# A change to a kernel

A Trainium2 kernel in raw Bass. Each change is traced through the code before it is run; then its result is given, and at the end why.

## The inputs

From the reference program:

~~~python
D_MODEL = 1024
BATCH = 1
SEQ = 1024
DEPTH = 1
DEC_BATCH = 8
DEC_SEQ = 4
PAST_LEN = 4096
PAGE_SIZE = 128
A_HEADS = 8
A_KV_HEADS = 2
A_HEAD_DIM = 64
IDX_HEADS = 4
IDX_DIM = 64
TOPK_MAX = 256
B_HEADS = 4
B_HEAD_DIM = 64
MEM_TOKENS = 256
MEM_HEADS = 4
MEM_HEAD_DIM = 128
D_FF = 2816
CONV_W = 3
NUM_BUCKETS = 32
MAX_DISTANCE = 128
Q_BLOCK = 128
EPS = 1e-6
A_Q = A_HEADS * A_HEAD_DIM
A_KV = A_KV_HEADS * A_HEAD_DIM
IDX_Q = IDX_HEADS * IDX_DIM
B_QK = B_HEADS * 2 * B_HEAD_DIM
B_V = B_HEADS * 2 * B_HEAD_DIM
GROUP_WIDTHS = (A_Q, A_KV, A_KV, IDX_Q, IDX_DIM, IDX_HEADS, B_QK, B_QK, B_V)
D_IN = sum(GROUP_WIDTHS)
MIX_WIDTH = A_Q + B_V
N_BIAS_HEADS = A_HEADS + B_HEADS
MEM_W = MEM_HEADS * MEM_HEAD_DIM
kernel_name = 'hybrid_dsa_diffattn_decoder_step'
~~~

The reference program's inputs, by name, type and shape:

~~~text
x_prompt: float32 [1, 1024, 1024]
x_sample: float32 [8, 4, 1024]
mem_prompt: float32 [1, 256, 1024]
cache_a_k: float32 [1, 320, 128, 2, 64]
cache_a_v: float32 [1, 320, 128, 2, 64]
cache_idx_k: float32 [1, 320, 128, 64]
cache_b_k: float32 [1, 320, 128, 4, 2, 64]
cache_b_v: float32 [1, 320, 128, 4, 128]
cache_mem_k: float32 [1, 8, 256, 4, 128]
cache_mem_v: float32 [1, 8, 256, 4, 128]
state_ffn_conv: float32 [1, 8, 2, 2816]
page_table: int32 [8, 32]
rel_bias: float32 [32, 12]
norm_mix: float32 [1, 1024]
w_in: float32 [1, 1024, 2628]
a_q_norm: float32 [1, 64]
a_k_norm: float32 [1, 64]
b_q_norm: float32 [1, 64]
b_k_norm: float32 [1, 64]
diff_lambda: float32 [1, 4, 64]
diff_subln: float32 [1, 128]
w_out: float32 [1, 1024, 1024]
norm_mem_x: float32 [1, 1024]
norm_mem_src: float32 [1, 1024]
w_mem_q: float32 [1, 1024, 512]
w_mem_kv: float32 [1, 1024, 1024]
mem_q_norm: float32 [1, 128]
mem_k_norm: float32 [1, 128]
w_mem_o: float32 [1, 512, 1024]
norm_ffn: float32 [1, 1024]
w_up: float32 [1, 1024, 2816]
w_gate: float32 [1, 1024, 2816]
ffn_conv_w: float32 [1, 3, 2816]
ffn_conv_b: float32 [1, 2816]
w_down: float32 [1, 2816, 1024]
~~~

## The kernel

This version passes the check below. Parts that the changes do not touch are left out, as marked.

~~~python
import math
from contextlib import ExitStack
import numpy as np
import concourse.bass as bass
from concourse import mybir
F32 = mybir.dt.float32
BF16 = mybir.dt.bfloat16
I32 = mybir.dt.int32
ACT = mybir.ActivationFunctionType
ALU = mybir.AluOpType
AX = mybir.AxisListType
P = 128
D = 1024
KC = D // P
SEQ = 1024
NB = SEQ // P
DEC_B, DEC_T = 8, 4
NS = DEC_B * DEC_T
NT = NB + 1
# ... lines 20 to 22 left out
TOPK = 256
A_H, A_KV, B_H, HD, IDX_H = 8, 2, 4, 64, 4
MEM, MEM_H, MEM_D = 256, 4, 128
# ... lines 26 to 101 left out
        self.eng, self.sem, self.n = eng, sem, 0
# ... lines 103 to 111 left out
class Stage:
    def __init__(self, nc, ctx, name):
        self.nc, self.ctx, self.name = nc, ctx, name
    def sb(self, n, shape, dt=F32):
        return self.ctx.enter_context(self.nc.sbuf_tensor(f"{self.name}_{n}", shape, dt))
# ... lines 117 to 126 left out
            for s in Stage.ended:
                pool.sem_clear(s)
    Stage.ended.clear()
COL = {}
_n = 0
for _name, _k in (("norm_mix", KC), ("norm_mem_x", KC), ("norm_mem_src", KC), ("norm_ffn", KC),
                  ("a_q", 1), ("b_q", 1), ("mem_q", 1), ("conv_b", FT), ("conv_w", 3 * FT)):
# ... lines 134 to 143 stand in the diff
    with ExitStack() as ctx:
        S = Stage(nc, ctx, "setup")
        M.const_setup = S.sb("const", [P, io["consts"].shape[1] - M.const.shape[1]])
        rows = S.sb("rows", [NCOL, P])
        rb32 = S.sb("rb32", [NBUCKET, 12])
        rb4 = S.sb("rb4", [P, 12])
        rbw = S.sb("rbw", [NBUCKET + 1, 12, P])
# ... lines 151 to 166 left out
        with nc.Block() as block:
            @block.sync
            def _(sp):
# ... lines 170 to 178 left out
                def rowload(name, src, k):
                    load(rows[COL[name]:COL[name] + k, :], src.rearrange("(k p) -> k p", p=P))
                rowload("norm_mix", io["norm_mix"][0], KC)
                rowload("norm_mem_x", io["norm_mem_x"][0], KC)
                rowload("norm_mem_src", io["norm_mem_src"][0], KC)
                rowload("norm_ffn", io["norm_ffn"][0], KC)
                for e in range(2):
                    load(rows[COL["a_q"]:COL["a_q"] + 1, 64 * e:64 * e + 64], io["a_q_norm"][:])
                    load(rows[COL["b_q"]:COL["b_q"] + 1, 64 * e:64 * e + 64], io["b_q_norm"][:])
                load(rows[COL["mem_q"]:COL["mem_q"] + 1, :], io["mem_q_norm"][:])
                rowload("conv_b", io["ffn_conv_b"][0], FT)
                load(rows[COL["conv_w"]:COL["conv_w"] + 3 * FT, :],
# ... lines 191 to 202 left out
            def _(act):
                load_x(act, io, M)
                for h in range(12):
                    act.wait_ge(bias_mm, h + 1)
                    nc.scalar.copy(toe[:, h, :], M.PS[:, h % 4, 0:3 * P]).then_inc(bias_cp, 1)
# ... lines 208 to 210 left out
            def _(dve):
# ... lines 212 to 236 left out
                nc.vector.tensor_reduce(lam2[:], lamw[:], axis=AX.X, op=ALU.add).then_inc(dve_ready, 1)
                dve.wait_ge(lam_exp, 1)
                link(nc.vector.tensor_tensor(lam[:], lam2e[:, 0:1], lam2e[:, 1:2], ALU.subtract))
                link(nc.vector.tensor_scalar(M.neg_lam[:], lam[:], LAM0, -1.0, ALU.add, ALU.mult))
                link(nc.vector.tensor_scalar(M.branch_coef[:], K("branch")[:, 1:2], M.neg_lam[:], None, ALU.mult))
                link(nc.vector.tensor_tensor(M.branch_coef[:], M.branch_coef[:], K("branch")[:, 0:1], ALU.add))
                link(nc.vector.tensor_scalar(M.gain_sub[:], M.gain_sub[:], 1.0 - LAM0, None, ALU.mult))
                link(nc.vector.tensor_copy(pt_f[:], pt_i[:]))
                for n, rk, table in (("b", RKB, M.gather_b), ("a", RKA, M.gather_a), ("i", RKI, M.gather_i)):
# ... lines 246 to 248 left out
                    for i in range(1, rk):
                        link(nc.vector.scalar_tensor_tensor(ix, pages[:, :, i], K(f"page_{n}")[:, i:i + 1], ix,
                                                            ALU.mult, ALU.add))
                    link(nc.vector.tensor_scalar(ix, ix, float(PAGE // rk), K(f"sub_{n}"), ALU.mult, ALU.add))
# ... lines 253 to 255 left out
                for n in ("a_q", "b_q"):
                    link(nc.vector.tensor_scalar(M.cols[:, COL[n]:COL[n] + 1], M.cols[:, COL[n]:COL[n] + 1],
                                                 HD ** -0.5, None, ALU.mult))
                dve.wait_ge(samp_mm, 1)
                for k in range(2):
                    link(nc.vector.tensor_copy(M.bias_s[:, k, :], M.PS[:, 5 + k, 0:P]))
                    for g in range(2):
                        link(nc.vector.tensor_tensor(M.bias_new[:, k, g, :], M.PS[:, 5 + k, P:P + NS],
                                                     K(f"new_mask{g}"), ALU.add))
# ... lines 265 to 279 left out
def norm_transpose_stage(nc, M, K, name, X, tiles, out, col, wait_x=None):
    with ExitStack() as ctx:
        S = Stage(nc, ctx, name)
        junk = M.PS[:, 6:8, :].rearrange("p b n -> p (b n)")
        ss = S.sb("ss", [P, NT])
        ms = S.sb("ms", [P, NT])
        rstd = S.sb("rstd", [P, NT])
# ... lines 287 to 289 left out
        with nc.Block() as block:
            @block.scalar
            def _(act):
                for t in tiles:
# ... lines 294 to 298 left out
                    nc.scalar.activation(junk[0:n, :], X[0:n, t, :], ACT.Square,
                                         accum_out=ss[0:n, t:t + 1]).then_inc(sq_done, 1)
            @block.gpsimd
            def _(pool):
                for t in tiles:
                    n = rows_of(t)
                    pool.wait_ge(sq_done, t + 1)
                    nc.gpsimd.tensor_scalar(ms[0:n, t:t + 1], ss[0:n, t:t + 1], 1.0 / D, EPS,
                                            ALU.mult, ALU.add).then_inc(ms_done, 1)
# ... lines 308 to 311 left out
            def _(dve):
                def evacuate(t):
                    n = rows_of(t)
                    dve.wait_ge(tr_done, t + 1)
                    for b in range(2):
                        last = nc.vector.tensor_tensor(
                            out[:, 4 * b:4 * b + 4, t * P:t * P + n],
                            M.PS[:, 2 * (t % 2) + b, 0:4 * n].rearrange("p (c n) -> p c n", c=4),
                            M.cols[:, col + 4 * b:col + 4 * b + 4].unsqueeze(2).to_broadcast([P, 4, n]), ALU.mult)
                    last.then_inc(evac_done, 1)
# ... lines 322 to 342 left out
def projection_stage(nc, M, K, name, XT, kc, tiles, w_dram, chunks, w=None, sq=None, beside=None):
    steps = [(j, t) for j in range(len(chunks)) for t in tiles]
# ... lines 345 to 347 left out
    normed = lambda s: count(s, lambda c: c.norm is not None)
# ... lines 349 to 352 left out
    with ExitStack() as ctx:
# ... lines 354 to 359 left out
        M.nat, M.kd = nat, kd
# ... lines 361 to 368 left out
        mm_done, act_done, ss_done, ms_done, rstd_done, nat_done, nat_mul, tr_done, evac_done = (
            S.sem(n) for n in ("mm_done", "act_done", "ss_done", "ms_done", "rstd_done", "nat_done",
                               "nat_mul", "tr_done", "evac_done"))
        side = beside(S, evac_done) if beside else None
        def wait_nat(eng, s):
            c = chunks[steps[s][0]]
            if c.norm:
                eng.wait_ge(nat_mul, normed(s + 1))
            if c.gains:
                eng.wait_ge(nat_done, count(s + 1, lambda c: c.gains is not None))
        with nc.Block() as block:
            @block.sync
            def _(sp):
                def load(j):
                    if j >= 2:
                        sp.wait_ge(mm_done, (j - 1) * T)
                    c = chunks[j]
                    if j == 0:
                        for x, first in enumerate(w_first):
                            sp.dma_start(w[:, 0, 2 * x:2 * x + 2, 0:c.width],
                                         w_dram[2 * x * P:(2 * x + 2) * P, c.off:c.off + c.width]
                                         .rearrange("(k p) n -> p k n", p=P)).then_inc(first, 16)
# ... lines 391 to 408 left out
            def _(pe):
# ... lines 410 to 424 left out
                for s, (j, t) in enumerate(steps):
# ... lines 426 to 428 left out
                    if s >= 3:
                        pe.wait_ge(act_done, s - 2)
                        if normed(s - 2):
                            pe.wait_ge(nat_mul, normed(s - 2))
# ... lines 433 to 438 left out
                    last.then_inc(mm_done, 1)
# ... lines 440 to 446 left out
            def _(act):
                def evacuate(s):
                    j, t = steps[s]
                    c = chunks[j]
                    if c.sources is None:
                        return
                    k = turned(s)
                    act.wait_ge(tr_done, k + 1)
                    for dst, src, gain in c.targets(t, rows_of(t), M.PS[:, 4 + k % 2, :]):
                        if gain is None:
                            last = nc.scalar.copy(dst, src)
                        else:
                            last = nc.scalar.activation(dst, src, ACT.Copy, scale=gain)
                    last.then_inc(evac_done, 1)
                for s, (j, t) in enumerate(steps):
                    c, n = chunks[j], rows_of(t)
                    act.wait_ge(mm_done, s + 1)
                    ps = M.PS[0:n, s % 3, :]
                    last = None
                    if c.norm:
                        if s >= 2 and normed(s - 1):
                            act.wait_ge(ss_done, normed(s - 1))
# ... lines 469 to 484 left out
            def _(pool):
                k = 0
                for s, (j, t) in enumerate(steps):
# ... lines 488 to 493 left out
                    nc.gpsimd.tensor_scalar(ms[0:n, s % 2, 0:h], ss[0:n, s % 2, 0:h], 1.0 / c.norm[1], EPS,
                                            ALU.mult, ALU.add).then_inc(ms_done, 1)
# ... lines 496 to 499 left out
            def _(dve):
                def sums(s, k):
# ... lines 502 to 505 left out
                    nc.vector.tensor_reduce(ss[0:n, s % 2, 0:cols // hd],
                                            sq[0:n, s % 2, 0:cols].rearrange("p (h d) -> p h d", d=hd),
                                            axis=AX.X, op=ALU.add).then_inc(ss_done, 1)
# ... lines 509 to 551 left out
class BlockScores:
    def __init__(self, nc, M, K, S, evac_done, step0):
        self.nc, self.M, self.K = nc, M, K
# ... lines 555 to 565 left out
        nc, M = self.nc, self.M
# ... lines 567 to 576 left out
    def act(self, eng, s):
        if not self.piece(s):
            return
        nc, M = self.nc, self.M
        n, i, k, a, b = self.piece(s)
        eng.wait_ge(self.i_done, n + 1)
        for y in range(2):
            if n:
                eng.wait_ge(self.used, 2 * n - 1 + y)
            nc.scalar.activation(self.relu[:, y, 0:b - a], M.PS[:, 6 + y, 0:b - a], ACT.Relu,
                                 scale=HD ** -0.5 * IDX_H ** -0.5).then_inc(self.relu_done, 1)
# ... lines 588 to 590 left out
        nc, M = self.nc, self.M
# ... lines 592 to 615 left out
        self.first = TOPK // P
# ... lines 617 to 620 left out
        self.steps = self.search()
# ... lines 622 to 788 left out
        last = nc.tensor.matmul(out[:, a:b], K("ident"), bias[:, a + o:b + o], start=False, stop=True,
                                skip_group_check=True)
    return last
def prompt_differential_stage(nc, io, M, K):
# ... lines 793 to 809 left out
    with ExitStack() as ctx:
# ... lines 811 to 830 left out
        with nc.Block() as block:
# ... lines 832 to 888 left out
            def _(act):
# ... lines 890 to 900 left out
                for what, n in order:
                    for x, blocks in enumerate(groups(what, n)):
# ... lines 903 to 912 left out
                        nc.scalar.copy(dst, src).then_inc(pt_ready, 1)
# ... lines 914 to 925 left out
            def _(pool):
                for n in range(N):
                    x = slice(n % 2, n % 2 + 1)
                    pool.wait_ge(o_sq, n + 1)
                    nc.gpsimd.tensor_scalar(oms[:, x], oss[:, x], 1.0 / (2 * HD), eps[:, x], ALU.mult,
                                            ALU.add).then_inc(o_ms, 1)
# ... lines 932 to 936 left out
            def _(dve):
# ... lines 938 to 954 left out
                for n, (i, h) in enumerate(heads):
# ... lines 956 to 965 left out
                    nc.vector.scalar_tensor_tensor(comb[:, n % 2, 0:nk], p1, r, p0, ALU.mult,
                                                   ALU.add).then_inc(comb_done, 1)
# ... lines 968 to 975 left out
    steps, n = [], 0
# ... lines 977 to 982 left out
def prompt_selective(nc, M, K, S):
    steps = selective_steps()
    first, mask_at = TOPK // P, M.top.at
# ... lines 986 to 1046 left out
    def turned(eng, copy, n, i, e):
        for x in range(1 if i < 4 else 2):
            k0, k1 = 4 * x, min(4 * x + 4, i + 1)
            eng.wait_ge(t_done[e], turned_before(n) + x + 1)
            copy(pt[:, e, k0:k1, :], slot(e, k0 * P, k1 * P).rearrange("p (k q) -> p k q", q=P)).then_inc(pt_done[e], 1)
# ... lines 1052 to 1132 left out
class Walk:
# ... lines 1134 to 1138 left out
        self.steps = []
# ... lines 1140 to 1160 left out
    def first(self, n):
# ... lines 1162 to 1173 left out
        return sum(not self.first(m) for m in range(n))
# ... lines 1175 to 1180 left out
def sample_attention(nc, io, M, K, S):
    walk = Walk()
    chunks, steps, fill = walk.chunks, walk.steps, walk.fill
# ... lines 1184 to 1211 left out
    cut = S.sb("cut", [P, 2])
# ... lines 1213 to 1222 left out
    def pool(eng):
# ... lines 1224 to 1260 left out
        nc.gpsimd.tensor_scalar(oms[:], oss[:], 1.0 / (2 * HD), EPS, ALU.mult, ALU.add).then_inc(o_ms, 1)
# ... lines 1262 to 1270 left out
    def pe(eng):
# ... lines 1272 to 1276 left out
        def index(n_i, h, g, a4):
            for j in range(4):
                eng.wait_ge(loaded[0][4 * g + j], 16 * (h + 1))
                t = bank(("i", h, g, a4, j))
                for q in range(4):
                    a = 4 * a4 + q
                    last = nc.tensor.transpose(t[:, q * P:(q + 1) * P], kv[:, 4 * g + j, a * P:(a + 1) * P], K("ident"))
                last.then_inc(t_full, 1)
            eng.wait_ge(t_read, fill["i", h, g, a4, 3] + 1)
            if n_i:
                eng.wait_ge(relu_done, n_i)
            else:
                eng.wait_ge(w_ready, 1)
            if h and g == 0 and a4 == 0:
                eng.wait_ge(sc_done, h)
            for e in range(2):
                s = slice(64 * e, 64 * e + 64)
                for j in range(4):
                    last = nc.tensor.matmul(M.PS[32 * j:32 * j + 32, L0 + e, :], M.QBI[s, 4 * g + j, :],
                                            kt[s, j, 0:CH], start=True, stop=True)
            last.then_inc(i_done, 1)
# ... lines 1298 to 1400 left out
        def outputs(n):
# ... lines 1402 to 1406 left out
            if n and walk.first(n):
                eng.wait_ge(mixed, walk.news.index(n - 1) + 1)
# ... lines 1409 to 1448 left out
    def act(eng):
        def turned(key, dst):
            x = fill[key]
            eng.wait_ge(t_full, x + 1)
            nc.scalar.copy(dst, M.PS[0:dst.shape[0], T0 + x % 2, 0:dst.shape[1]]).then_inc(t_read, 1)
        def relu(dst, src, n_i):
            eng.wait_ge(i_done, n_i + 1)
            nc.scalar.activation(dst, src, ACT.Relu, scale=HD ** -0.5 * IDX_H ** -0.5).then_inc(relu_done, 1)
# ... lines 1457 to 1466 left out
        for step in steps:
# ... lines 1468 to 1474 left out
            elif step[0] == "I":
# ... lines 1476 to 1478 left out
                nc.scalar.copy(score[s, 0:SEGW], M.PS[s, L0:L1 + 1, :].rearrange("p b n -> p (b n)")).then_inc(sc_done, 1)
# ... lines 1480 to 1494 left out
    def dve(eng):
        link = Chain(eng, chain)
        def cuts():
# ... lines 1498 to 1515 left out
            nc.vector.tensor_reduce(cut_t[:, :, 1], work[0:NS, 0:SEGS * TOPK].rearrange("p (s n) -> p s n", s=SEGS),
                                    axis=AX.X, op=ALU.add).then_inc(cut_ready, 1)
# ... lines 1518 to 1542 left out
        for step in steps:
            if step[0] == "I" and step[1] == NCI - 1:
                eng.wait_ge(sc_mm, NCI + 1)
                eng.wait_ge(sc_done, NCI)
                nc.vector.tensor_tensor(score[96:128, SEGW:SEGW + NS], M.PS[96:128, L1, 0:NS], K("idx_mask")[96:128],
                                        ALU.add).then_inc(sc_done, 1)
# ... lines 1549 to 1551 left out
            elif step[0] == "s":
# ... lines 1553 to 1558 left out
                if walk.first(n):
                    nc.vector.tensor_reduce(nmax[:, x], M.PS[:, L0, 0:w], axis=AX.X, op=ALU.max,
                                            negate=True).then_inc(st_done, 1)
                else:
                    link(nc.vector.tensor_reduce(cmax[:], M.PS[:, L0, 0:w], axis=AX.X, op=ALU.max, negate=True))
# ... lines 1564 to 1567 left out
            elif step[0] == "o":
# ... lines 1569 to 1573 left out
                if walk.first(n):
# ... lines 1575 to 1577 left out
                else:
                    eng.wait_ge(a_ready, walk.rescaled(n) + 1)
                    link(nc.vector.scalar_tensor_tensor(tot[:], tot[:], alpha[:, x], csum[:, x], ALU.mult, ALU.add))
                    eng.wait_ge(pv_done, n + 1)
                    nc.vector.scalar_tensor_tensor(oacc[:, 0:kw], oacc[:, 0:kw], alpha[:, x], M.PS[:, L1, 0:kw],
                                                   ALU.mult, ALU.add).then_inc(o_done, 1)
# ... lines 1584 to 1600 left out
            elif step[0] == "f":
                n = step[1]
                f = walk.news.index(n)
# ... lines 1604 to 1608 left out
                else:
                    nc.vector.tensor_tensor(part, M.PS[0:NS, L1, :], part, ALU.add).then_inc(mixed, 1)
# ... lines 1611 to 1614 left out
        nc.vector.tensor_reduce(oss[:], osq[:].rearrange("p (h d) -> p h d", h=4), axis=AX.X, op=ALU.add).then_inc(o_ss, 1)
# ... lines 1616 to 1638 left out
def residual_stage(nc, M, K, name, lhs, kc, w_dram, ncol, store=None, spare=None):
    tiles = [0, 1, NB] + list(range(2, NB))
    steps = [(q, t) for q in range(D // ncol) for t in tiles]
    with ExitStack() as ctx:
        S = Stage(nc, ctx, name)
        w = (S.sb("w", [P, kc, ncol]), spare)
        fold = S.sb("fold", [P, NS])
        quarter = S.sb("quarter", [P, 2, ncol])
        w_loaded = [S.sem(f"w_loaded{i}") for i in range(2)]
        first_at = [kc * x // 4 for x in range(5)]
        w_first = [S.sem(f"w_first{i}") for i in range(4)]
        mm_done, added, stored = S.sem("mm_done"), S.sem("added"), S.store_sem("stored")
        q_mm, q_read, fold_ready = S.sem("q_mm"), S.sem("q_read"), S.sem("fold_ready")
        with nc.Block() as block:
            @block.sync
            def _(sp):
                def load(q):
                    if q >= 2:
                        sp.wait_ge(mm_done, (q - 1) * NT)
# ... lines 1658 to 1661 left out
                    for x, first in enumerate(w_first):
                        c0, c1 = first_at[x:x + 2]
                        sp.dma_start(w[0][:, c0:c1], rows[:, c0:c1]).then_inc(first, 16)
                load(0)
                n = 0
                for s, (q, t) in enumerate(steps):
                    if t == 0 and q + 1 < D // ncol:
                        load(q + 1)
                    if store is not None:
                        sp.wait_ge(added, s + 1)
# ... lines 1672 to 1676 left out
            def _(pe):
                def quarters(q):
                    if q >= 2:
                        pe.wait_ge(q_read, q - 1)
                    for c in range(kc):
                        j = c % 4
                        last = nc.tensor.matmul(M.PS[32 * j:32 * j + 32, 4 + q % 2, 0:ncol], lhs(c, NB),
                                                w[q % 2][:, c, :], start=(c < 4), stop=(c + 4 >= kc))
                    last.then_inc(q_mm, 1)
                for s, (q, t) in enumerate(steps):
                    if t == 0 and q:
                        pe.wait_ge(w_loaded[q % 2], 16 * ((q + 1) // 2))
                    if s >= 4:
                        pe.wait_ge(added, s - 3)
                    if t == NB:
                        pe.wait_ge(q_read, q + 1)
                        if q == 0:
                            pe.wait_ge(fold_ready, 3)
                        last = nc.tensor.matmul(M.PS[0:NS, s % 4, 0:ncol], fold[:], quarter[:, q % 2, :],
                                                start=True, stop=True)
                    else:
                        for c in range(kc):
                            if s == 0 and c in first_at:
                                pe.wait_ge(w_first[first_at.index(c)], 16)
                            last = nc.tensor.matmul(M.PS[:, s % 4, 0:ncol], lhs(c, t), w[q % 2][:, c, :],
                                                    start=(c == 0), stop=(c == kc - 1))
                    last.then_inc(mm_done, 1)
                    if t == 0:
                        quarters(q)
            @block.scalar
            def _(act):
                for q in range(D // ncol):
                    act.wait_ge(q_mm, q + 1)
                    if q >= 2:
                        act.wait_ge(mm_done, (q - 2) * NT + tiles.index(NB) + 1)
                    nc.scalar.copy(quarter[:, q % 2, :], M.PS[:, 4 + q % 2, 0:ncol]).then_inc(q_read, 1)
            @block.vector
            def _(dve):
                for j in range(1, 4):
                    if j >= 2:
                        dve.wait_ge(fold_ready, j - 1)
                    nc.vector.tensor_tensor(fold[:], K("ident")[:, 0:NS] if j == 1 else fold[:],
                                            K("ident")[:, NS * j:NS * (j + 1)], ALU.add).then_inc(fold_ready, 1)
                for s, (q, t) in enumerate(steps):
                    n = rows_of(t)
                    dve.wait_ge(mm_done, s + 1)
                    x = M.X[0:n, t, q * ncol:(q + 1) * ncol]
# ... lines 1724 to 1733 stand in the diff
        fold = S.sb("fold", [P, NS])
        quarter = S.sb("quarter", [P, 2, half])
        junk = S.sb("junk", [P, D])
        ss, ms, rstd = (S.sb(n, [P, len(normed)]) for n in ("ss", "ms", "rstd"))
        xs = S.sb("xs", [P, 2, D])
        w_first = [[S.sem(f"w_first{q}_{x}") for x in range(2)] for q in range(2)]
        mm_done, added, q_mm, q_read, fold_ready = (S.sem(n) for n in ("mm_done", "added", "q_mm", "q_read", "fold_ready"))
# ... lines 1741 to 1763 stand in the diff
                    if c % (kc // 2) == 0:
                        pe.wait_ge(w_first[q][c // (kc // 2)], 16)
                def quarters():
                    for q in range(2):
                        for c in range(kc):
                            j = c % 4
                            last = nc.tensor.matmul(M.PS[32 * j:32 * j + 32, 4 + q, :], lhs(c, NB), w[:, q, c, :],
                                                    start=(c < 4), stop=(c + 4 >= kc))
                        last.then_inc(q_mm, 1)
                def turn(k):
                    n = rows(k)
                    pe.wait_ge(scaled, k + 1)
                    if k:
                        pe.wait_ge(evac_done, k)
                    for c in range(KC):
# ... lines 1779 to 1825 stand in the diff
                    n = rows(k)
                    pool.wait_ge(sq_done, k + 1)
                    nc.gpsimd.tensor_scalar(ms[0:n, k:k + 1], ss[0:n, k:k + 1], 1.0 / D, EPS,
                                            ALU.mult, ALU.add).then_inc(ms_done, 1)
                    pool.wait_ge(ms_done, k + 1)
                    nc.gpsimd.tensor_tensor(rstd[0:n, k:k + 1], ms[0:n, k:k + 1], M.neg_half[0:n, 0:1],
                                            ALU.pow).then_inc(rstd_done, 1)
            @block.vector
            def _(dve):
                def scale(k):
                    n = rows(k)
                    dve.wait_ge(rstd_done, k + 1)
                    if k >= 2:
                        dve.wait_ge(tr_done, k - 1)
# ... lines 1840 to 1846 stand in the diff
                    for b in range(2):
                        last = nc.vector.tensor_tensor(
                            out[:, 4 * b:4 * b + 4, t * P:t * P + n],
                            M.PS[:, 6 + b, 0:4 * n].rearrange("p (c n) -> p c n", c=4),
                            M.cols[:, gains + 4 * b:gains + 4 * b + 4].unsqueeze(2).to_broadcast([P, 4, n]), ALU.mult)
                    last.then_inc(evac_done, 1)
                def add(s):
                    t, q = steps[s]
                    n = rows_of(t)
                    dve.wait_ge(mm_done, s + 1)
                    if reload:
                        dve.wait_ge(M.x_loaded[t], 32)
                    x = M.X[0:n, t, q * half:(q + 1) * half]
                    nc.vector.tensor_tensor(x, M.PS[0:n, s % 4, :], x, ALU.add).then_inc(added, 1)
                for j in range(1, 4):
                    if j >= 2:
# ... lines 1863 to 1883 stand in the diff
    return [
        Chunk(0, 512, norm=(512, MEM_D),
              gains=lambda t, n, s: [(M.kd[0:n, s, :].rearrange("p (h d) -> p h d", d=MEM_D),
                                      M.nat[0:n, s, :].rearrange("p (h d) -> p h d", d=MEM_D),
                                      M.gain_mk[0:n].unsqueeze(1).to_broadcast([n, MEM_H, MEM_D]))],
              sources=lambda t, n, s: [M.kd[0:n, s, m * P:(m + 1) * P] for m in range(4)],
# ... lines 1890 to 1894 left out
def memory_chunks_q(M):
    gain = lambda: M.cols[:, COL["mem_q"]:COL["mem_q"] + 1]
# ... lines 1897 to 1903 left out
def memory_prompt_stage(nc, M, K):
    items = [(t, h) for t in range(NB) for h in range(MEM_H)]
    scale = MEM_D ** -0.5
    with ExitStack() as ctx:
# ... lines 1908 to 1917 left out
        with nc.Block() as block:
            @block.tensor
            def _(pe):
# ... lines 1921 to 1935 left out
                for n, (t, h) in enumerate(items):
# ... lines 1937 to 1956 left out
            def _(act):
                def turned_outputs(t):
                    act.wait_ge(ot_tr, t + 1)
                    nc.scalar.copy(M.QTB[:, :, t * P:(t + 1) * P],
                                   M.PS[:, 6 + t % 2, :].rearrange("p (h q) -> p h q", h=4)).then_inc(ot_done, 1)
                for n, (t, h) in enumerate(items):
# ... lines 1963 to 1966 left out
                    nc.scalar.activation(prob[:, n % 2, :], M.PS[:, n % 2, 0:MEM], ACT.Exp, scale=scale,
# ... lines 1968 to 1972 left out
                    nc.scalar.copy(pt[:, n % 2, :], M.PS[:, 2 + n % 2, 0:MEM]).then_inc(pt_ready, 1)
# ... lines 1974 to 1977 left out
            def _(dve):
# ... lines 1979 to 1987 left out
                for n, (t, h) in enumerate(items):
                    m = nm[:, n % 4:n % 4 + 1]
                    dve.wait_ge(s_done, n + 1)
                    link(nc.vector.tensor_reduce(m, M.PS[:, n % 2, 0:MEM], axis=AX.X, op=ALU.max, negate=True))
                    nc.vector.tensor_scalar(m, m, scale, None, ALU.mult).then_inc(nm_done, 1)
# ... lines 1993 to 1997 left out
def memory_sample_stage(nc, io, M, K):
    seqs = list(range(DEC_B))
    scale = MEM_D ** -0.5
    with ExitStack() as ctx:
# ... lines 2002 to 2014 left out
        with nc.Block() as block:
# ... lines 2016 to 2068 left out
            def _(act):
                for b in seqs:
# ... lines 2071 to 2076 left out
                    if b % 4 == 3:
# ... lines 2078 to 2081 left out
                        nc.scalar.copy(pt[:], M.PS[:, 3, 0:2 * P]).then_inc(pt_ready, 1)
            @block.vector
            def _(dve):
                link = Chain(dve, chain)
                for g in range(2):
                    dve.wait_ge(s_done, 4 * (g + 1))
                    link(nc.vector.tensor_reduce(nm[:], M.PS[:, 2, 0:MEM], axis=AX.X, op=ALU.max, negate=True))
                    nc.vector.tensor_scalar(nm[:], nm[:], scale, None, ALU.mult).then_inc(nm_done, 1)
# ... lines 2090 to 2099 left out
def ffn_stage(nc, io, M, K, XT, H):
# ... lines 2101 to 2105 left out
    before = len(Stage.ended)
    with ExitStack() as ctx:
# ... lines 2108 to 2125 left out
        with nc.Block() as block:
# ... lines 2127 to 2148 left out
            def _(pe):
# ... lines 2150 to 2155 left out
                for f in range(FT):
# ... lines 2157 to 2161 left out
                    for x in range(3):
                        if f >= 1:
                            pe.wait_ge(g_read, 3 * (f - 1) + x + 1)
                        for c in range(KC):
                            last = nc.tensor.matmul(M.PS[:, G0 + x, 0:TW], wg[:, f % 2, c, :],
                                                    XT[:, c, x * TW:(x + 1) * TW], start=(c == 0), stop=(c == KC - 1))
# ... lines 2168 to 2171 left out
                    for x in range(3):
                        if f >= 1:
                            pe.wait_ge(h_done, 3 * (f - 1) + x + 1)
                        for c in range(KC):
                            last = nc.tensor.matmul(M.PS[:, U0 + x, 0:TW], wu[:, f % 2, c, :],
                                                    XT[:, c, x * TW:(x + 1) * TW], start=(c == 0), stop=(c == KC - 1))
# ... lines 2178 to 2180 left out
            def _(act):
                act.wait_ge(zeroed, 1)
                for f in range(FT):
# ... lines 2184 to 2188 left out
                    nc.scalar.copy(seqs[:, :, 0:2], M.PS[:, ST, 0:16].rearrange("p (b w) -> p b w", w=2)
                                   ).then_inc(g_ready, 1)
                    for x in range(2):
                        act.wait_ge(g_mm, 3 * f + x + 1)
                        nc.scalar.copy(b[:, 2 + x * TW:2 + (x + 1) * TW], M.PS[:, G0 + x, 0:TW]).then_inc(g_read, 1)
                    act.wait_ge(g_mm, 3 * f + 3)
                    nc.scalar.copy(b[:, 2 + 2 * TW:S0], M.PS[:, G0 + 2, 0:LAST])
                    nc.scalar.copy(seqs[:, :, 2:6], M.PS[:, G0 + 2, LAST:TW].rearrange("p (b t) -> p b t", t=4)
# ... lines 2197 to 2200 left out
                    nc.scalar.copy(tail[:, 0:2], b[:, SEQ:S0])
                    nc.scalar.copy(tail[:, 2:18].rearrange("p (b w) -> p b w", w=2), seqs[:, :, 4:6]
# ... lines 2203 to 2206 left out
            def _(dve):
# ... lines 2208 to 2210 left out
                for f in range(FT):
                    b, o = gb[:, f % 2, :], gc[:, f % 2, 0:WO]
                    cw = lambda j: M.cols[:, COL["conv_w"] + j * FT + f:COL["conv_w"] + j * FT + f + 1]
                    cb = M.cols[:, COL["conv_b"] + f:COL["conv_b"] + f + 1]
                    dve.wait_ge(g_read, 3 * f + 3)
                    dve.wait_ge(g_ready, f + 1)
                    link(nc.vector.tensor_scalar(o, b[:, 0:WO], cw(0), cb, ALU.mult, ALU.add))
                    link(nc.vector.scalar_tensor_tensor(o, b[:, 1:1 + WO], cw(1), o, ALU.mult, ALU.add))
                    nc.vector.scalar_tensor_tensor(o, b[:, 2:2 + WO], cw(2), o, ALU.mult, ALU.add).then_inc(conv_done, 1)
# ... lines 2220 to 2236 left out
def build(nc, io, const_at):
    with ExitStack() as ctx:
        def sb(c, n, shape, dt=F32):
            return c.enter_context(nc.sbuf_tensor(n, shape, dt))
        M = Memory()
# ... lines 2242 to 2244 left out
        M.PS = ctx.enter_context(nc.psum_tensor("PS", [P, 8, 512], F32))
        M.x_loaded = [ctx.enter_context(nc.semaphore(f"x_loaded{t}")) for t in range(NT)]
        M.gathered = [[ctx.enter_context(nc.semaphore(f"gathered{x}_{i}")) for i in range(8)] for x in range(2)]
        M.mem_loaded = ctx.enter_context(nc.semaphore("mem_loaded"))
        M.X = sb(ctx, "X", [P, NT, D])
        M.XT = sb(ctx, "XT", [P, KC, NTOK])
        M.flat = M.XT[:].rearrange("p k n -> p (k n)")
        ncst = max(o + w for n, (_, o, w) in const_at.items() if not for_setup(n))
        M.ident = sb(ctx, "ident_f", [P, P])
        M.cols = sb(ctx, "cols", [P, NCOL])
        M.neg_half = sb(ctx, "neg_half", [P, 16])
        M.bias_scr = nc.dram_tensor("bias_scratch", [12, P * 3 * P], F32)
        M.neg_lam = sb(ctx, "neg_lam", [P, 1])
        M.zero_col = sb(ctx, "zero_col", [P, 1])
# ... lines 2259 to 2265 left out
        with ExitStack() as c1:
# ... lines 2267 to 2276 left out
            with ExitStack() as c2:
# ... lines 2278 to 2292 left out
                with ExitStack() as c3:
# ... lines 2294 to 2297 left out
                    with ExitStack() as c4:
# ... lines 2299 to 2304 left out
                        with ExitStack() as c5:
# ... lines 2306 to 2308 left out
                            norm_transpose_stage(nc, M, K, "n1", M.X, range(NT), M.XT, COL["norm_mix"],
                                                 lambda t: (M.x_loaded[t], 16))
                            projection_stage(nc, M, K, "in", M.XT, KC, range(NT), io["w_in"][0], input_chunks(M, io),
                                             M.X[:, 0:8, :].rearrange("p t (e n) -> p (t e) n", n=512)
                                             .rearrange("p (a k) n -> p a k n", a=2),
                                             M.X[:, NB, :].rearrange("p (a n) -> p a n", a=2),
# ... lines 2315 to 2323 left out
                    sample_mix_stage(nc, M, K, "sx", M.mix_s, KC,
                                     lambda c: (M.QTA if c < 4 else M.QTB)[:, c % 4, SEQ:NTOK])
            clear_semaphores(nc)
            M.mem_dram = io["mem_prompt"][0]
            with ExitStack() as c2:
                M.mem_s = sb(c2, "mem_s", [NS, 512])
                M.KMT = sb(c2, "KMT", [P, 4, MEM])
                M.VM = sb(c2, "VM", [P, 2, 512])
                M.QBM = sb(c2, "QBM", [P, 4, DEC_B, 32])
                with ExitStack() as c3:
                    mt = sb(c3, "memT", [P, KC, MEM])
                    with ExitStack() as c4:
# ... lines 2336 to 2342 stand in the diff
                        def _(dve):
                            nc.vector.memset(M.QBM[:], 0.0)
                    projection_stage(nc, M, K, "kv", mt, KC, range(2), io["w_mem_kv"][0], memory_chunks_kv(M, io))
                    projection_stage(nc, M, K, "mq", M.XT, KC, range(NT), io["w_mem_q"][0], memory_chunks_q(M))
                memory_prompt_stage(nc, M, K)
                memory_sample_stage(nc, io, M, K)
                sample_mix_stage(nc, M, K, "sm", M.mem_s, 4, lambda c: M.QTB[:, c, SEQ:NTOK])
            residual_norm_stage(nc, M, K, "mo", lambda c, t: M.QTB[:, c, t * P:t * P + rows_of(t)], 4,
                                io["w_mem_o"][0], M.XT, COL["norm_ffn"])
        H = sb(ctx, "H", [P, FT, NTOK])
        ffn_stage(nc, io, M, K, M.XT, H)
        def store(t, a, b):
            if t < NB:
                return io["y_p"][0, t * P:(t + 1) * P, a:b], M.X[:, t, a:b]
            return io["y_s"].rearrange("b t d -> (b t) d")[:, a:b], M.X[0:NS, NB, a:b]
        residual_stage(nc, M, K, "dn", lambda c, t: H[:, c, t * P:t * P + rows_of(t)], FT, io["w_down"][0], 256, store,
                       M.flat[:, 0:FT * 256].rearrange("p (k n) -> p k n", k=FT))
INPUTS = ["x_prompt", "x_sample", "mem_prompt", "cache_a_k", "cache_a_v", "cache_idx_k", "cache_b_k", "cache_b_v",
          "cache_mem_k", "cache_mem_v", "state_ffn_conv", "page_table", "rel_bias", "norm_mix", "w_in", "a_q_norm",
          "a_k_norm", "b_q_norm", "b_k_norm", "diff_lambda", "diff_subln", "w_out", "norm_mem_x", "norm_mem_src",
# ... lines 2363 to 2379 left out
    io = {n: nc.dram_tensor(n, a.shape, mybir.dt.from_np(a.dtype), kind="ExternalInput").ap()
          for n, a in arrays.items()}
# ... lines 2382 to 2385 left out
~~~

## The check

Each version is built for the chip and then run in the instruction-level simulator with its race detector on. The run must end, and the outputs must be finite and agree with the reference within bounds. A version can fail by a data race, a semaphore race, a deadlock, NaN or inf, wrong values, a read of memory that it has not written, or a refusal by the build. The simulator fills memory that was never written with NaN and refuses most reads of bytes that still belong to an earlier tile.

## Change 1, to the kernel above

~~~diff
--- before.py
+++ after.py
@@ -134,10 +134,12 @@
     COL[_name] = _n
     _n += _k
 NCOL = _n
-def load_x(eng, io, M):
-    for t in range(NB):
-        eng.dma_start(M.X[:, t, :], io["x_prompt"][0, t * P:(t + 1) * P, :]).then_inc(M.x_loaded[t], 16)
-    eng.dma_start(M.X[0:NS, NB, :], io["x_sample"].rearrange("b t d -> (b t) d")).then_inc(M.x_loaded[NB], 16)
+def load_x(eng, io, M, a=0, b=NT):
+    for t in range(a, b):
+        if t < NB:
+            eng.dma_start(M.X[:, t, :], io["x_prompt"][0, t * P:(t + 1) * P, :]).then_inc(M.x_loaded[t], 16)
+        else:
+            eng.dma_start(M.X[0:NS, NB, :], io["x_sample"].rearrange("b t d -> (b t) d")).then_inc(M.x_loaded[NB], 16)
 def head_bias(M, a, b):
     return bass.AP(M.bias_scr, P - 1, [[3 * P - 1, P], [P * 3 * P, 12], [1, 2 * P]])[:, a:b, :]
 def setup_stage(nc, io, M, K):
@@ -1724,10 +1726,13 @@
                     nc.vector.tensor_tensor(x, M.PS[0:n, s % 4, 0:ncol], x, ALU.add).then_inc(added, 1)
 def residual_norm_stage(nc, M, K, name, lhs, kc, w_dram, XT, col, reload=None, mem=None):
     half = D // 2
-    tiles = [0, 1, NB] + list(range(2, NB))
-    steps = [(t, q) for t in tiles for q in range(2)]
-    normed = [("mem", t) for t in range(2 if mem else 0)] + [("x", t) for t in tiles]
-    first = len(normed) - NT
+    steps = [(t, q) for q in range(2) for t in range(4)] + [(t, q) for t in (4, NB, 5, 6, 7) for q in range(2)]
+    normed = [("x", t, steps.index((t, 1))) for t in (0, 1, 2, 3, 4, NB, 5, 6, 7)]
+    if mem:
+        normed[4:4] = [("mem", t, 8) for t in range(2)]
+    END = len(steps) + 4
+    def due(s):
+        return [k for k, (what, t, whole) in enumerate(normed) if whole == s]
     with ExitStack() as ctx:
         S = Stage(nc, ctx, name)
         w = S.sb("w", [P, 2, kc, half])
@@ -1741,23 +1746,23 @@
         sq_done, ms_done, rstd_done, scaled, tr_done, evac_done = (S.sem(n) for n in (
             "sq_done", "ms_done", "rstd_done", "scaled", "tr_done", "evac_done"))
         def source(k):
-            what, t = normed[k]
+            what, t = normed[k][0:2]
             return mem[0][:, t, :] if what == "mem" else M.X[0:rows_of(t), t, :]
         def rows(k):
-            what, t = normed[k]
+            what, t = normed[k][0:2]
             return P if what == "mem" else rows_of(t)
         with nc.Block() as block:
             @block.sync
             def _(sp):
                 w_rows = w_dram.rearrange("(k p) n -> p k n", p=P)
-                if mem:
-                    sp.dma_start(mem[0][:], M.mem_dram.rearrange("(t p) d -> p t d", p=P)).then_inc(M.mem_loaded, 16)
                 for q in range(2):
                     for x in range(2):
                         c = slice(x * kc // 2, (x + 1) * kc // 2)
                         sp.dma_start(w[:, q, c, :], w_rows[:, c, q * half:(q + 1) * half]).then_inc(w_first[q][x], 16)
-                if reload:
-                    reload(sp)
+                    if reload:
+                        reload(sp, *((0, 2) if q == 0 else (2, NT)))
+                if mem:
+                    sp.dma_start(mem[0][:], M.mem_dram.rearrange("(t p) d -> p t d", p=P)).then_inc(M.mem_loaded, 16)
             @block.tensor
             def _(pe):
                 def weights(q, c):
@@ -1779,47 +1784,46 @@
                         last = nc.tensor.transpose(M.PS[:, 6 + c // 4, (c % 4) * n:(c % 4 + 1) * n],
                                                    xs[0:n, k % 2, c * P:(c + 1) * P], K("ident")[0:n, 0:n])
                     last.then_inc(tr_done, 1)
-                for s, (t, q) in enumerate(steps):
-                    if s >= 4:
-                        pe.wait_ge(added, s - 3)
-                    if t == NB:
-                        pe.wait_ge(q_read, q + 1)
-                        pe.wait_ge(fold_ready, 3)
-                        last = nc.tensor.matmul(M.PS[0:NS, s % 4, :], fold[:], quarter[:, q, :], start=True, stop=True)
-                    else:
-                        for c in range(kc):
-                            if s < 2:
-                                weights(q, c)
-                            last = nc.tensor.matmul(M.PS[:, s % 4, :], lhs(c, t), w[:, q, c, :],
-                                                    start=(c == 0), stop=(c == kc - 1))
-                    last.then_inc(mm_done, 1)
-                    if s == 1:
-                        quarters()
-                        for k in range(first):
-                            turn(k)
-                    if q == 1 and s >= 5:
-                        turn(first + s // 2 - 2)
-                turn(first + NT - 2)
-                turn(first + NT - 1)
+                for s in range(END):
+                    if s < len(steps):
+                        t, q = steps[s]
+                        if s >= 4:
+                            pe.wait_ge(added, s - 3)
+                        if t == NB:
+                            pe.wait_ge(q_read, q + 1)
+                            pe.wait_ge(fold_ready, 3)
+                            last = nc.tensor.matmul(M.PS[0:NS, s % 4, :], fold[:], quarter[:, q, :], start=True,
+                                                    stop=True)
+                        else:
+                            for c in range(kc):
+                                if t == 0:
+                                    weights(q, c)
+                                last = nc.tensor.matmul(M.PS[:, s % 4, :], lhs(c, t), w[:, q, c, :],
+                                                        start=(c == 0), stop=(c == kc - 1))
+                        last.then_inc(mm_done, 1)
+                        if s == 7:
+                            quarters()
+                    for k in due(s - 3):
+                        turn(k)
             @block.scalar
             def _(act):
                 def square(k):
-                    what, t = normed[k]
+                    what, t = normed[k][0:2]
                     if what == "mem":
                         act.wait_ge(M.mem_loaded, 16)
                     else:
-                        act.wait_ge(added, 2 * (k - first) + 2)
+                        act.wait_ge(added, normed[k][2] + 1)
                     if k:
                         act.wait_ge(sq_done, k)
                     nc.scalar.activation(junk[0:rows(k), :], source(k), ACT.Square,
                                          accum_out=ss[0:rows(k), k:k + 1]).then_inc(sq_done, 1)
-                for k in range(first):
-                    square(k)
-                for q in range(2):
-                    act.wait_ge(q_mm, q + 1)
-                    nc.scalar.copy(quarter[:, q, :], M.PS[:, 4 + q, :]).then_inc(q_read, 1)
-                for k in range(first, len(normed)):
-                    square(k)
+                for s in range(END):
+                    if s == 8:
+                        for q in range(2):
+                            act.wait_ge(q_mm, q + 1)
+                            nc.scalar.copy(quarter[:, q, :], M.PS[:, 4 + q, :]).then_inc(q_read, 1)
+                    for k in due(s):
+                        square(k)
             @block.gpsimd
             def _(pool):
                 for k in range(len(normed)):
@@ -1840,7 +1844,7 @@
                     nc.vector.tensor_scalar(xs[0:n, k % 2, :], source(k), rstd[0:n, k:k + 1], None,
                                             ALU.mult).then_inc(scaled, 1)
                 def evacuate(k):
-                    what, t = normed[k]
+                    what, t = normed[k][0:2]
                     n = rows(k)
                     out, gains = (mem[2], mem[1]) if what == "mem" else (XT, col)
                     dve.wait_ge(tr_done, k + 1)
@@ -1863,21 +1867,13 @@
                         dve.wait_ge(fold_ready, j - 1)
                     nc.vector.tensor_tensor(fold[:], K("ident")[:, 0:NS] if j == 1 else fold[:],
                                             K("ident")[:, NS * j:NS * (j + 1)], ALU.add).then_inc(fold_ready, 1)
-                for k in range(first):
-                    scale(k)
-                for i in range(NT):
-                    add(2 * i)
-                    add(2 * i + 1)
-                    if i == 0:
-                        for k in range(first):
-                            evacuate(k)
-                    else:
-                        scale(first + i - 1)
-                    if i >= 2:
-                        evacuate(first + i - 2)
-                scale(first + NT - 1)
-                evacuate(first + NT - 2)
-                evacuate(first + NT - 1)
+                for s in range(END + 1):
+                    if s < len(steps):
+                        add(s)
+                    for k in due(s - 2):
+                        scale(k)
+                    for k in due(s - 4):
+                        evacuate(k)
 def memory_chunks_kv(M, io):
     mk = io["p_mem_k"][0, 0].rearrange("m h d -> m (h d)")
     mv = io["p_mem_v"][0, 0].rearrange("m h d -> m (h d)")
@@ -2336,7 +2332,7 @@
                         mem = sb(c4, "mem", [P, 2, D])
                         residual_norm_stage(
                             nc, M, K, "wo", lambda c, t: (M.QTA if c < 4 else M.QTB)[:, c % 4, t * P:t * P + rows_of(t)],
-                            KC, io["w_out"][0], M.XT, COL["norm_mem_x"], lambda eng: load_x(eng, io, M),
+                            KC, io["w_out"][0], M.XT, COL["norm_mem_x"], lambda eng, a, b: load_x(eng, io, M, a, b),
                             (mem, COL["norm_mem_src"], mt))
                     with nc.Block() as block:
                         @block.vector
~~~

### Trace

1. The diff, hunk by hunk.
- `load_x` gains `a=0, b=NT`. It touches `M.X`, `io["x_prompt"]`, `io["x_sample"]` and `M.x_loaded[t]`.
- `steps`, `normed`, `END` and `due` replace the old `tiles`/`first` scheme, with a third field `whole` per entry.
- `source` and `rows` unpack two fields.
- In sync, the order becomes weights q=0, reload tiles 0..1, weights q=1, reload tiles 2..8, then `mem[0]` on `M.mem_loaded`.
- The PE loop runs over `END`: banks `s % 4`, `quarters()` after s=7 (banks 4, 5), `turn(k)` for `due(s - 3)` (banks 6, 7; `xs`).
- ACT: `square` waits on `added`; the two quarter copies come at s=8; squares run at `due(s)`.
- DVE: `evacuate` unpacks two fields; the loop does `add(s)`, then `scale` for `due(s - 2)`, then `evacuate` for `due(s - 4)`.
- The caller's lambda takes `a, b`.

2. Tables by hand. `steps`: s=0..3 are (0..3, q0), s=4..7 are (0..3, q1), s=8,9 tile 4, s=10,11 tile NB, s=12,13 tile 5, s=14,15 tile 6, s=16,17 tile 7. The length is 18, so END=22. `steps.index((t, 1))` gives 4, 5, 6, 7, 9, 11, 13, 15, 17. In the "wo" stage `mem` is given, so `normed[4:4]` inserts two entries with whole 8. The result is k=0..3 for x0..x3 (4, 5, 6, 7), k=4 and 5 for mem (8, 8), k=6 for x4 (9), k=7 for NB (11), and k=8, 9, 10 for 13, 15, 17. Each k is turned by s=20 at the latest (PE loop to 21) and evacuated by s=21 (DVE loop to 22), so none is dropped.

3. Loads. Is any tile loaded twice or not at all? The calls are `(0, 2)` and `(2, NT)`, which cover 0..8 once; setup's `load_x(act, io, M)` uses the defaults and covers 0..8. Each `x_loaded[t]` gets its second 16 here, and `add` waits for 32 with `dve.wait_ge(M.x_loaded[t], 32)`. That holds for whatever tile order is used. `mem` is loaded last, and `square` waits `M.mem_loaded` for 16 before reading it. The later issue only delays it.

4. Weights. With `if t == 0: weights(q, c)`, s=0 waits both halves of q0 and s=4 both halves of q1. Steps 1..3 use q0 and 5..7 use q1, all later on the PE, and `quarters()` after s=7 reads both. Every weight read is covered.

5. Squares. Does `square(k)` read a whole row? For x0 it waits `added` >= 5, meaning add(0) and add(4) are both done, since the DVE adds in order of s. For x4 it waits 10, which covers s=8 and 9. For NB it waits 12, which covers s=10 and 11. The sums are read complete.

6. Quarters. The PE at s=10 waits `q_read` >= 1 and `fold_ready` >= 3. ACT makes the copies at its s=8, after square(0..3), which need `added` 5..8. Those adds sit at DVE s=4..7, ahead of anything that needs s=10. No cycle arises there. Bank reuse by `s % 4` keeps `added >= s - 3`.

7. The xs and bank 6/7 handshakes. The waits are:
- `turn(k)`: `pe.wait_ge(scaled, k + 1)` and, if k, `pe.wait_ge(evac_done, k)`, so evacuate(k-1) must be finished.
- `scale(k)`: `rstd_done` >= k+1 and, for k >= 2, `dve.wait_ge(tr_done, k - 1)`, so turn(k-2) must be finished.
- `evacuate(k)`: `tr_done` >= k+1, and one increment of `evac_done` after its two bank copies.

The first trips:
- DVE s=6: add(6), scale(0). DVE s=7: add(7), scale(1).
- PE s=7: matmul, quarters, turn(0), with `tr_done`=1.
- DVE s=8: add(8), scale(2) needs `tr_done` 1, evacuate(0) makes `evac_done`=1.
- PE s=8: matmul, turn(1) needs `scaled` 2 and `evac_done` 1, `tr_done`=2.
- DVE s=9: add(9), scale(3) needs `tr_done` 2, evacuate(1) makes `evac_done`=2.
- PE s=9: matmul, turn(2) needs `scaled` 3 and `evac_done` 2, `tr_done`=3.

All of these are satisfied.

8. The crowded trip, s=10. Can two scales in a row be served? The PE at s=10 issues the NB matmul, so `mm_done`=11, then `due(7)` = k 3: turn(3) waits `scaled` >= 4 (met) and `evac_done` >= 3. The DVE at s=10 does add(10), then `due(8)` = k 4 and 5.
- scale(4): `tr_done` >= 3 is met by turn(2); `rstd_done` >= 5 comes from the mem square on ACT and then Pool, which depend only on `mem_loaded`. It goes through.
- scale(5): `tr_done` >= 4 needs turn(3).
- turn(3) needs `evac_done` >= 3, which is evacuate(2).
- evacuate(2) is `due(6)`, placed in the same DVE iteration after the scales: `for k in due(s - 4): evacuate(k)` follows `for k in due(s - 2): scale(k)`.

So the DVE waits for turn(3) at scale(5), the PE waits for evacuate(2) at turn(3), and evacuate(2) is behind scale(5) on the same in-order queue. The cycle is closed. No other instruction raises `tr_done` or `evac_done`, and the values stand at 3 and 2.

9. Recheck of the count at fault. Is `evac_done` perhaps incremented per bank? `last.then_inc(evac_done, 1)` stands outside `for b in range(2)`, so once per k; it is 2 at that point. `tr_done` is likewise raised after the c loop. The old order avoided the cycle: both mem scales were k=0 and 1, which have no `tr_done` wait. In the new order they are k=4 and 5, and do.

10. Remaining places. In the "mo" stage `mem` is None, every `due` holds at most one k, and scale(4), at s=11, needs `tr_done` 3, already reached at PE s=9, with evacuate(3) in that same trip; that stage would run, but is never reached. The lambda's argument count matches `reload(sp, *(...))`. No operand shapes or memories changed.

11. Weighing. The accesses before s=10 are ordered by waits, so no race or unwritten read was found ahead of the stall. The stall in the "wo" stage does not depend on timing: `tr_done` is stuck at 3 with 4 required, and `evac_done` at 2 with 3 required. The forecast is a deadlock between the DVE and PE at scale(5) and turn(3).

Verdict before the run: it deadlocks (chance of passing: 2 in 100).

### Result

The version deadlocked.

~~~text
DeadlockException: Deadlock detected!
simulate(): machine quiescent with 32 timeline(s) still parked — deadlock:
  core 0 I-14613: parked on SemWait { wait: SyncWait { sync_type: semaphore, id: 238, ant_name: Some("wo_evac_done"), wait_mode: sem_ge_imm, wait_value: Some(3), wait_reg: None }, receive_overhead_ns: 29 }
  core 0 I-14776: parked on SemWait { wait: SyncWait { sync_type: semaphore, id: 229, ant_name: Some("wo_added"), wait_mode: sem_ge_imm, wait_value: Some(12), wait_reg: None }, receive_overhead_ns: 4 }
  core 0 I-14818: parked on SemWait { wait: SyncWait { sync_type: semaphore, id: 233, ant_name: Some("wo_sq_done"), wait_mode: sem_ge_imm, wait_value: Some(8), wait_reg: None }, receive_overhead_ns: 35 }
[cut]
~~~

## Trying a fix

Step 8 found it: `wo_evac_done` wanting 3 is turn(3), behind DVE's scale(5); `wo_added` 12 is square(7), `wo_sq_done` 8 is Pool's k=7. The message is cut. Evacuations must lead the trip: after scales they block turn(3), and after add(12) they would block turn(5).

~~~diff
--- before.py
+++ after.py
@@ -1869,10 +1869,10 @@
                                             K("ident")[:, NS * j:NS * (j + 1)], ALU.add).then_inc(fold_ready, 1)
                 for s in range(END + 1):
+                    for k in due(s - 4):
+                        evacuate(k)
                     if s < len(steps):
                         add(s)
                     for k in due(s - 2):
                         scale(k)
-                    for k in due(s - 4):
-                        evacuate(k)
 def memory_chunks_kv(M, io):
     mk = io["p_mem_k"][0, 0].rearrange("m h d -> m (h d)")
~~~

At s=10 evacuate(2) frees turn(3), which frees scale(5). At s=12 evacuate(4) frees turn(5), so the PE reaches the matmul that add(12) needs; merely swapping scale and evacuate would stall there. Each evacuation's turn is issued one PE trip earlier, so leading adds no cycle. Counts, buffers and waits are unchanged in both stages. A fault in code not reached before remains the main risk. Chance of passing: 93 in 100.

The patched version passed the check.

The run confirms that both stages now end with right values; it tests the two moves only together, and the patched version was not run on a chip. This is a cure. It gives up issuing a trip's add or scale ahead of a pending evacuation. "Evacuations must lead the trip" is too broad: evacuate(2) has to precede scale(5), evacuate(3) scale(6) at s=11, and evacuate(4) add(12); the recount shows no such need in the other trips of this stage, nor in any trip of the "mo" stage.

## Why change 1 failed

The rule comes from the code: scale(k) needs turn(k-2), which for k >= 3 needs evacuate(k-3), so that evacuate has to stand earlier on the DVE queue. In the kernel before the change the mem scales were k=0 and 1, which have no `tr_done` wait.

A chip would hang too (not run): the Trainium skill's VectorE queue is strict FIFO, and its hang guide, Debugging Trainium Hangs, names unsatisfiable semaphore waits.

The trace in hindsight. Step 8 decided it, and it holds on recount; step 9's counts hold too. One clause of step 8 is too narrow: the mem square does not depend only on `mem_loaded`, since it also waits on `sq_done` and stands on the ACT queue behind square(0..3) and the two quarter copies. All of these complete, so the verdict is unaffected. The trace stopped at the first cycle and did not follow the next two trips: at s=11 scale(6) before evacuate(3) would close another, through turn(4), and at s=12 add(12) before evacuate(4) a third, through turn(5). Step 10's statement about the "mo" stage holds on recount for the failing version; the patched version moves that stage's evacuations ahead as well, and it ran to the end.

To carry over. When work is inserted into a software pipeline whose stages hand buffers back and forth, list each in-order engine's queue for the trip where two items fall due together and for the trips that follow until both are drained, and check that every wait's release does not stand behind it on that same queue, directly or through another engine.
